# A change to a kernel

A Trainium2 kernel in Tile. Each change is traced through the code before it is run; then its result is given, and at the end why.

## The inputs

From the reference program:

~~~python
D_MODEL = 1024
BATCH = 1
SEQ = 512
DEPTH = 1
MEM_LEN = 256
HG_HEADS = 4
HG_KEY_DIM = 128
HG_VAL_DIM = 128
HG_CHUNK = 64
HG_QK = HG_HEADS * HG_KEY_DIM
HG_V = HG_HEADS * HG_VAL_DIM
SB_HEADS = 8
SB_HEAD_DIM = 64
SB_W = SB_HEADS * SB_HEAD_DIM
SB_BLOCK = 128
XA_HEADS = 4
XA_HEAD_DIM = D_MODEL // XA_HEADS
XA_W = XA_HEADS * XA_HEAD_DIM
N_GROUPS = 4
EXPERTS_PER_GROUP = 4
N_EXPERTS = N_GROUPS * EXPERTS_PER_GROUP
TOP_K_INNER = 2
EXPERT_FF = 512
IN_SPLITS = (HG_QK, HG_QK, HG_V, HG_V, SB_W, SB_W, SB_W, D_MODEL, D_MODEL)
N_IN = HG_QK * 2 + HG_V * 2 + SB_W * 3 + D_MODEL * 2
LN_EPS = 1e-5
RMS_EPS = 1e-6
DN_ALPHA = (2 * DEPTH) ** 0.25
DN_BETA = (8 * DEPTH) ** -0.25
kernel_name = "hybrid_hgrn2_stickbreaking_hmoe_deepnorm"
_drawn_inputs = setup_inputs
def setup_inputs(seed: int = 0) -> dict:
    key = jax.random.key(seed)
    ks = jax.random.split(key, 32)
    f32 = jnp.float32
    def nrm(k, shape, scale):
        return jax.random.normal(k, shape, f32) * scale
    def gain(k, shape):
        return jnp.ones(shape, f32) + 0.02 * jax.random.normal(k, shape, f32)
    return {
        "x": nrm(ks[0], (BATCH, SEQ, D_MODEL), 1.0),
        "mem": nrm(ks[1], (BATCH, MEM_LEN, D_MODEL), 1.0),
        "ln_in_g": gain(ks[2], (D_MODEL,)),
        "ln_in_b": nrm(ks[3], (D_MODEL,), 0.02),
        "w_in": nrm(ks[4], (DEPTH, D_MODEL, N_IN), D_MODEL ** -0.5),
        "hg_lb_logits": nrm(ks[5], (DEPTH + 1, HG_QK), 0.1),
        "hg_norm_g": gain(ks[6], (DEPTH, HG_VAL_DIM)),
        "w_branch_a": nrm(ks[7], (DEPTH, HG_V, D_MODEL), HG_V ** -0.5 * DN_BETA),
        "w_branch_b": nrm(ks[8], (DEPTH, SB_W, D_MODEL), SB_W ** -0.5 * DN_BETA),
        "w_mix_out": nrm(ks[9], (DEPTH, D_MODEL, D_MODEL), D_MODEL ** -0.5 * DN_BETA),
        "ln1_g": gain(ks[10], (DEPTH, D_MODEL)),
        "ln1_b": nrm(ks[11], (DEPTH, D_MODEL), 0.02),
        "xa_wq": nrm(ks[12], (DEPTH, D_MODEL, XA_W), D_MODEL ** -0.5),
        "xa_wk": nrm(ks[13], (DEPTH, D_MODEL, XA_W), D_MODEL ** -0.5),
        "xa_wv": nrm(ks[14], (DEPTH, D_MODEL, XA_W), D_MODEL ** -0.5 * DN_BETA),
        "xa_wo": nrm(ks[15], (DEPTH, XA_W, D_MODEL), XA_W ** -0.5 * DN_BETA),
        "ln2_g": gain(ks[16], (DEPTH, D_MODEL)),
        "ln2_b": nrm(ks[17], (DEPTH, D_MODEL), 0.02),
        "router_wg": nrm(ks[18], (DEPTH, D_MODEL, N_GROUPS), D_MODEL ** -0.5),
        "router_bg": nrm(ks[19], (DEPTH, N_GROUPS), 0.01),
        "router_we": nrm(ks[20], (DEPTH, D_MODEL, N_EXPERTS), D_MODEL ** -0.5),
        "router_be": nrm(ks[21], (DEPTH, N_EXPERTS), 0.01),
        "moe_w1": nrm(ks[22], (DEPTH, N_EXPERTS, D_MODEL, EXPERT_FF), D_MODEL ** -0.5),
        "moe_w3": nrm(ks[23], (DEPTH, N_EXPERTS, D_MODEL, EXPERT_FF), D_MODEL ** -0.5),
        "moe_w2": nrm(ks[24], (DEPTH, N_EXPERTS, EXPERT_FF, D_MODEL), EXPERT_FF ** -0.5 * DN_BETA),
        "ln3_g": gain(ks[25], (DEPTH, D_MODEL)),
        "ln3_b": nrm(ks[26], (DEPTH, D_MODEL), 0.02),
    }
def setup_inputs(seed=0):
    import zlib
    import numpy as np
    out = dict(_drawn_inputs(seed))
    spreads = {}
    factors = {'hg_lb_logits': 4.735,
     'hg_norm_g': 27.669,
     'router_bg': 22.019,
     'router_be': 34.094,
     'ln3_g': 21.811,
     'ln3_b': 21.869}
    for name, (base, spread) in spreads.items():
        noise = np.random.default_rng([zlib.crc32(name.encode()), seed]).standard_normal(out[name].shape)
        drawn = base * np.exp(spread * noise) if base else spread * noise
        out[name] = __import__('jax').numpy.asarray(drawn.astype(out[name].dtype))
    for name, factor in factors.items():
        out[name] = (out[name] * factor).astype(out[name].dtype)
    return out
~~~

## The kernel

This version passes the check below. Parts that the changes do not touch are left out, as marked.

~~~python
from contextlib import ExitStack
import concourse.bass as bass
import concourse.tile as tile
from concourse import mybir
from concourse._compat import with_exitstack
F32 = mybir.dt.float32
F32R = mybir.dt.float32r
BF = mybir.dt.bfloat16
I8 = mybir.dt.int8
I32 = mybir.dt.int32
AF = mybir.ActivationFunctionType
ALU = mybir.AluOpType
AX = mybir.AxisListType
P = 128
T = 512
NT = 4
D = 1024
ALPHA = 2.0 ** 0.25
class Weights:
    def __init__(self, nc, ahead):
        self.nc, self.ahead = nc, ahead
        self.src, self.raw_free, self.raw, self.parts = [], [], {}, {}
        self.out_free, self.placed, self.own = [], {}, {}
        self.loaded = self.split = 0
    def add(self, ap):
        self.src.append(ap)
        return len(self.src) - 1
    def buffers(self, raw=(), out=()):
        self.raw_free += raw
        self.out_free += out
        self.load()
    def load(self):
        while self.raw_free and self.loaded < len(self.src):
            ap, buf = self.src[self.loaded], self.raw_free.pop(0)
            self.nc.sync.dma_start(buf.rearrange("p (k n) -> p k n", n=ap.shape[-1]), ap)
            self.raw[self.loaded] = buf
            self.loaded += 1
# ... lines 38 to 54 left out
    def get(self, j):
        self.prepare(j + self.ahead)
        return self.parts[j]
    def done(self, j):
        del self.parts[j]
        if j in self.own:
            self.out_free.append(self.own.pop(j))
@with_exitstack
def tile_kernel(ctx, tc, x, mem, ln_in_g, ln_in_b, w_in, hg_lb_logits, hg_norm_g, w_branch_a, w_branch_b,
# ... lines 64 to 68 left out
    pp = ctx.enter_context(tc.tile_pool(name="pp", bufs=1))
    ps = ctx.enter_context(tc.tile_pool(name="ps", bufs=4, space=bass.MemoryType.PSUM))
    def tap(name, ap):
        if dbg and name in dbg:
            nc.sync.dma_start(dbg[name], ap)
# ... lines 74 to 76 left out
    W = Weights(nc, 2)
    def block(w, c0, nk):
        return [W.add(w[2 * q * P:(2 * q + 2) * P, c0:c0 + 512].rearrange("(k p) n -> p k n", p=P))
                for q in range(nk // 2)]
# ... lines 81 to 97 left out
    def acc():
        return ps.tile([P, 512], F32, tag="acc", name=nc.get_next_instruction_name() + "_acc")
    def msp():
        return ps.tile([P, 512], F32, tag="ms", name=nc.get_next_instruction_name() + "_ms")
    def slot(i, shape, dt=F32, name=None):
        return pp.tile(shape, dt, tag=f"slot{i}", name=name)
    def work(name, shape, dt=F32, bufs=2):
        return pp.tile(shape, dt, tag=name, bufs=bufs, name=nc.get_next_instruction_name() + name)
    xres = pp.tile([P, NT, D], F32, name="xres")
# ... lines 107 to 111 left out
    ones = pp.tile([1, P], F32, name="ones")
    nc.vector.memset(ones, 1.0)
    gb_in = pp.tile([P, 2, D], F32, tag="gb", name="gb_in")
    for i in range(4):
        a = ps.tile([P, 512], F32, tag="acc", name=f"gbacc{i}")
        nc.tensor.matmul(a, ones, gb_row.rearrange("p a d -> p (a d)")[:, i * 512:(i + 1) * 512], start=True, stop=True)
        nc.scalar.copy(gb_in[:, i // 2, (i % 2) * 512:(i % 2 + 1) * 512], a)
    def row_bcast(ap, n):
        return bass.AP(tensor=ap.tensor, offset=ap.offset, ap=[[0, P], [1, n]])
    def load_gb(g, b):
        t = pp.tile([P, 2, D], F32, tag="gb", name=nc.get_next_instruction_name() + "gb")
        nc.gpsimd.dma_start(t[:, 0], row_bcast(g, D))
        nc.gpsimd.dma_start(t[:, 1], row_bcast(b, D))
        return t[:, 0], t[:, 1]
    raws = pp.tile([P, 4, 1024], F32, name="raws")
    outs = pp.tile([P, 4, 2, 1024], F32R, name="outs")
# ... lines 128 to 130 left out
    ident = pp.tile([P, P], F32, name="ident")
    nc.gpsimd.memset(ident, 1.0)
    nc.gpsimd.affine_select(ident, ident, pattern=[[-1, P]], compare_op=ALU.is_equal, fill=0.0, base=0,
                            channel_multiplier=1)
    mhalf = pp.tile([P, 16], F32, name="mhalf")
    nc.gpsimd.memset(mhalf, -0.5)
    lbl = pp.tile([P, 2, 4], F32, name="lbl")
    for r in range(2):
        nc.gpsimd.dma_start(lbl[:, r], hg_lb_logits[r].rearrange("(h p) -> p h", p=P))
    normg = pp.tile([P, P], F32, name="normg")
    nc.gpsimd.dma_start(normg, row_bcast(hg_norm_g, P))
    masks = pp.tile([P, 7, 64], I8, name="masks")
# ... lines 143 to 147 left out
        nc.gpsimd.affine_select(mk, mk, pattern=[[-2 * m, nb], [0, m]], compare_op=ALU.is_ge, fill=0.0, base=0,
                                channel_multiplier=1)
        nc.gpsimd.affine_select(mk, mk, pattern=[[2 * m, nb], [0, m]], compare_op=ALU.is_gt, fill=0.0, base=m,
                                channel_multiplier=-1)
    def mm3(o, lh, ll, rh, rl, start, stop):
        nc.tensor.matmul(o, lh, rh, start=start, stop=False)
        nc.tensor.matmul(o, lh, rl, start=False, stop=False)
        nc.tensor.matmul(o, ll, rh, start=False, stop=stop)
    def split(hi, lo, src):
        nc.scalar.copy(hi, src)
        nc.vector.tensor_tensor(lo, src, hi.bitcast(F32), op=ALU.subtract)
    side = []
    def tick(n=1.0):
        for s in list(side):
            s[1] -= n
            while s[1] <= 0:
                try:
                    s[1] += next(s[0]) or 1
                except StopIteration:
                    side.remove(s)
                    break
    def begin(gen, wait=0):
        side.append([gen, wait])
    def finish(gen=None):
        while side:
            tick()
    def rsqrt(o, v):
        nc.gpsimd.tensor_tensor(o, v, mhalf[:, :v.shape[-1]], op=ALU.pow)
    def layer_norm(xt, gb):
        st = work("bnst", [P, 2, 6])
        for i in range(2):
            nc.vector.bn_stats(st[:, i], xt[:, i * 512:(i + 1) * 512])
        mv = work("bnmv", [P, 4])
        nc.vector.bn_aggr(mv[:, 0:2], st.rearrange("p a b -> p (a b)"))
        nc.vector.tensor_scalar(mv[:, 2:3], mv[:, 1:2], 1e-5, None, op0=ALU.add)
        rsqrt(mv[:, 3:4], mv[:, 2:3])
        nc.vector.scalar_tensor_tensor(xt, xt, mv[:, 0:1], gb[0], op0=ALU.subtract, op1=ALU.mult)
        nc.vector.scalar_tensor_tensor(xt, xt, mv[:, 3:4], gb[1], op0=ALU.mult, op1=ALU.add)
    def transposed(xt, hi, lo, t, nk=8):
        for q in range(nk // 4):
            p = msp()
            for i in range(4):
                nc.tensor.transpose(p[:, i * P:(i + 1) * P], xt[:, (4 * q + i) * P:(4 * q + i + 1) * P], ident)
            pv = p.rearrange("p (k n) -> p k n", n=P)
            split(hi[q][:, :, t * P:(t + 1) * P], lo[q][:, :, t * P:(t + 1) * P], pv)
    def piece(a, qi, qn, w, xh, xl, nk=2):
        for kk in range(nk):
            k = nk * qi + kk
            mm3(a, xh(k), xl(k), w[0][:, kk], w[1][:, kk], k == 0, k == nk * qn - 1)
    def natural(qs, xh, xl, evac, tiles=range(NT)):
        accs = [acc() for t in tiles]
        for qi, j in enumerate(qs):
            w = W.get(j)
            for t, a in zip(tiles, accs):
                piece(a, qi, len(qs), w, lambda k: xh(k, t), lambda k: xl(k, t))
                if j == qs[-1]:
                    evac(t, a)
                tick()
            W.done(j)
    def natural_major(qss, xh, xl, evac, before=None):
# ... lines 208 to 233 left out
    hTl = [slot(i + 2, [P, 4, T], F32R, name=f"hTl{i}") for i in (0, 1)]
    def cols(ts):
        return lambda k, t: ts[k // 4][:, k % 4, t * P:(t + 1) * P]
    def rows(ts):
        return lambda k: ts[k // 4][:, k % 4]
    V = slot(4, [P, NT, 512], name="hgV")
    def start_tile(t):
        transposed(xres[:, t], hTh, hTl, t)
        if t + 1 < NT:
            layer_norm(xres[:, t + 1], (gb_in[:, 0], gb_in[:, 1]))
# ... lines 244 to 247 left out
    lb = pp.tile([P, 8], F32, name="lb")
    lbm = pp.tile([P, 4], F32, name="lbm")
# ... lines 250 to 256 left out
    FF = slot(5, [P, 4, T], name="hgF")
    K = slot(7, [P, 4, T], name="hgK")
    Q = slot(8, [P, 4, T], name="hgQ")
    ST = slot(9, [P, 4, 4, P], name="hgST")
    def ev_f(h, a):
        sg = work("w2k", [P, T], bufs=7)
        nc.scalar.activation(sg, a, AF.Sigmoid)
        nc.vector.tensor_scalar(FF[:, h], sg, lb[:, 4 + h:5 + h], lb[:, h:h + 1], op0=ALU.mult, op1=ALU.add)
        nc.vector.tensor_scalar(K[:, h], FF[:, h], -1.0, 1.0, op0=ALU.mult, op1=ALU.add)
# ... lines 266 to 275 left out
    G = slot(10, [P, NT, 512], name="hgG")
    oTa_h = oTa_l = None
    def hgrn():
# ... lines 279 to 311 left out
        tc_ = pp.tile([P, 16], F32, name="tchunk")
# ... lines 313 to 316 left out
        S = None
        for c in range(4):
# ... lines 319 to 332 left out
            if c < 3:
# ... lines 334 to 345 left out
                S = S2
# ... lines 347 to 360 left out
    QS = slot(11, [P, 4, T], name="sbQ")
    KS = slot(12, [P, 4, T], name="sbK")
    VS = slot(13, [P, NT, 512], name="sbV")
    def ev_g(t, a):
        sg = work("w2k", [P, T], bufs=7)
        nc.scalar.activation(sg, a, AF.Sigmoid)
        nc.vector.tensor_tensor(sg, a, sg, op=ALU.mult)
        nc.vector.tensor_tensor(G[:, t].rearrange("p (h v) -> p h v", v=P), sg.rearrange("p (h v) -> p h v", v=P),
                                normg[:, None, :].to_broadcast([P, 4, P]), op=ALU.mult)
# ... lines 370 to 373 left out
    Y = [pp.tile([P, 4, T], F32, tag="gb", name="ya0"), None]
# ... lines 375 to 404 left out
        def turn(pr, e, b):
            if b == 0:
                AT[pr, e] = slot((4, 7)[e], [P, 4, T], name=f"sbAT{pr}{e}")
            be = wts.pop((pr, e, b))
            n = (b + 1) * P
            tp = msp()
            for j in range(b + 1):
                nc.tensor.transpose(tp[:, j * P:(j + 1) * P], be[:, j * P:(j + 1) * P], ident)
            nc.scalar.copy(AT[pr, e][:, :b + 1, b * P:n], tp[:, :n].rearrange("p (j n) -> p j n", n=P))
        def values(pr, e):
            h = 2 * pr + e
            es = slice(64 * e, 64 * e + 64)
            if e == 0:
                o[pr] = msp()
            for j in range(4):
                nc.tensor.matmul(o[pr][es, j * P:], VS[:, j, h * 64:(h + 1) * 64], AT[pr, e][:, j, j * P:],
                                 start=j == 0, stop=j == 3)
            if e == 1:
                split(oTb_h[:, pr], oTb_l[:, pr], o[pr])
# ... lines 424 to 435 left out
    for cb in range(2):
        trans(q_ba[cb], lambda k: oTa_h[:, k], lambda k: oTa_l[:, k],
              lambda m, a: nc.vector.tensor_tensor(Y[cb][:, m], Y[cb][:, m], a, op=ALU.mult))
    gt = [slot(5 + cb, [P, 4, T], name=f"gateb{cb}") for cb in range(2)]
    for cb in range(2):
        trans(q_gb[cb], rows(hTh), rows(hTl), lambda m, a: nc.scalar.activation(gt[cb][:, m], a, AF.Sigmoid))
    finish()
    tap("ma0", Y[0])
# ... lines 444 to 448 left out
    for cb in range(2):
        def ev_b(m, a):
            g = gt[cb][:, m]
            nc.vector.tensor_tensor(g, g, a, op=ALU.mult)
            nc.vector.tensor_tensor(g, g, Y[cb][:, m], op=ALU.add)
            split(mTh[cb][:, m], mTl[cb][:, m], g)
        trans(q_bb[cb], lambda k: oTb_h[:, k], lambda k: oTb_l[:, k], ev_b)
    tap("m", mTh[0].bitcast(F32))
    gb1 = load_gb(ln1_g, ln1_b)
    def residual(cb):
        def ev(t, a):
            s = xres[:, t, cb * 512:(cb + 1) * 512]
            nc.vector.scalar_tensor_tensor(s, s, ALPHA, a, op0=ALU.mult, op1=ALU.add)
        return ev
    meTh = slot(9, [P, 8, 256], F32R, name="meTh")
    meTl = slot(10, [P, 8, 256], F32R, name="meTl")
    def mem_side():
        yield 4
        for t in range(2):
            transposed(memt[:, t], [meTh[:, 0:4], meTh[:, 4:8]], [meTl[:, 0:4], meTl[:, 4:8]], t)
            yield 2
    begin(mem_side())
    natural(q_mix[0], cols(mTh), cols(mTl), residual(0))
    finish()
    def ev_mix1(c, t, a):
        residual(1)(t, a)
        layer_norm(xres[:, t], gb1)
# ... lines 476 to 483 left out
    def x1_side():
        yield 8
        for t in range(NT):
            transposed(xres[:, t], x1h, x1l, t)
            yield 4
    begin(x1_side())
    for cb in range(2):
        trans(q_k[cb], lambda k: meTh[:, k], lambda k: meTl[:, k],
              lambda m, a: split(KXh[:, 4 * cb + m], KXl[:, 4 * cb + m], a), n=256)
    def project_v(cb):
        cs = slice(cb * 512, (cb + 1) * 512)
        natural(q_v[cb], lambda k, t: meTh[:, k, t * P:(t + 1) * P], lambda k, t: meTl[:, k, t * P:(t + 1) * P],
                lambda t, a: split(VXh[:, t, cs], VXl[:, t, cs], a), tiles=range(2))
    project_v(0)
    finish()
    gb2 = load_gb(ln2_g, ln2_b)
    qT, oX = {}, {}
    def project_q(hp):
        for i in range(2):
            qT[2 * hp + i] = slot(((4, 7), (11, 12))[hp][i], [P, 2, 2, T], F32R, name=f"qX{hp}{i}")
        def ev_q(m, a):
            t = qT[2 * hp + m // 2]
            split(t[:, 0, m % 2], t[:, 1, m % 2], a)
        trans(q_xq[hp], rows(x1h), rows(x1l), ev_q)
    PT = {}
    def scores(h):
        pt = [msp(), msp()]
        for tp in range(2):
            s = msp()
            for u in range(2):
                t = 2 * tp + u
                for kk in range(2):
                    mm3(s[:, u * 256:(u + 1) * 256], qT[h][:, 0, kk, t * P:(t + 1) * P],
                        qT[h][:, 1, kk, t * P:(t + 1) * P], KXh[:, 2 * h + kk], KXl[:, 2 * h + kk], kk == 0, kk == 1)
            mx = work("xamx", [P, 8], bufs=4)
            nc.vector.tensor_reduce(mx[:, 0:2], s.rearrange("p (u m) -> p u m", u=2), op=ALU.max, axis=AX.X)
            nc.vector.tensor_scalar(mx[:, 2:4], mx[:, 0:2], -1.0 / 16, None, op0=ALU.mult)
            ex = work("w2k", [P, 512], bufs=7)
            for u in range(2):
                us = slice(u * 256, (u + 1) * 256)
                nc.scalar.activation(ex[:, us], s[:, us], AF.Exp, bias=mx[:, 2 + u:3 + u], scale=1.0 / 16,
                                     accum_out=mx[:, 4 + u:5 + u])
            nc.vector.reciprocal(mx[:, 6:8], mx[:, 4:6])
            for u in range(2):
                us = slice(u * 256, (u + 1) * 256)
                nc.vector.tensor_scalar(ex[:, us], ex[:, us], mx[:, 6 + u:7 + u], None, op0=ALU.mult)
            yield 3
            for u in range(2):
                t = 2 * tp + u
                for mc in range(2):
                    nc.tensor.transpose(pt[mc][:, t * P:(t + 1) * P], ex[:, u * 256 + mc * P:u * 256 + (mc + 1) * P],
                                        ident)
        PT[h] = []
        for mc in range(2):
# ... lines 538 to 540 left out
            PT[h].append((hi, lo))
        yield 2
    def attend(h):
        oX[h] = slot((4, 7, 11, 12)[h], [P, 2, 2, T], F32R, name=f"oX{h}")
        for vc in range(2):
            o = msp()
            c0 = h * 256 + vc * P
            for mc in range(2):
                mm3(o, VXh[:, mc, c0:c0 + P], VXl[:, mc, c0:c0 + P], *PT[h][mc], mc == 0, mc == 1)
            split(oX[h][:, 0, vc], oX[h][:, 1, vc], o)
            yield 1
    def cross(heads):
        for h in heads:
            yield from scores(h)
            yield from attend(h)
    project_q(0)
    begin(cross((0, 1)))
    project_q(1)
    finish()
    def cross2():
        yield from scores(2)
        yield from scores(3)
    begin(cross2())
    for i, j in enumerate(q_wo[0]):
        w = slot(i, [P, 2, 1024], F32R, name=f"wo{i}")
        W.placed[j] = (w[:, 0], w[:, 1])
# ... lines 567 to 572 left out
    def oc(part):
        return lambda k, t: oX[k // 2][:, part, k % 2, t * P:(t + 1) * P]
    m13 = slot(13, [P, 2 * D], name="m13")
    used = [0]
    def take(shape, dt=F32):
        n = 1
        for d in shape:
            n *= d
        w = n if dt != BF else n // 2
        t = m13[:, used[0]:used[0] + w]
        used[0] += w
        t = t if dt == F32 else t.bitcast(dt)
        names = "abc"[:len(shape)]
        if len(shape) == 1:
            return t
        return t.rearrange(f"p ({' '.join(names)}) -> p {' '.join(names)}", **{n: d for n, d in zip(names, shape)})
    wr = take([8, 20], F32)
    nc.gpsimd.dma_start(wr[:, :, 0:4], router_wg[0].rearrange("(k p) n -> p k n", p=P))
    nc.gpsimd.dma_start(wr[:, :, 4:20], router_we[0].rearrange("(k p) n -> p k n", p=P))
    rbias = take([20], F32)
    nc.gpsimd.dma_start(rbias[:, 0:4], row_bcast(router_bg, 4))
    nc.gpsimd.dma_start(rbias[:, 4:20], row_bcast(router_be, 16))
    w4 = take([4], F32)
    nc.gpsimd.iota(w4, pattern=[[-1, 4]], base=4, channel_multiplier=0, allow_small_or_imprecise_dtypes=True)
    off_row = take([1], F32)
    nc.gpsimd.iota(off_row, pattern=[[0, 1]], base=0, channel_multiplier=1, allow_small_or_imprecise_dtypes=True)
    slots_b = take([P], BF)
    nc.gpsimd.iota(slots_b, pattern=[[1, P]], base=0, channel_multiplier=0, allow_small_or_imprecise_dtypes=True)
    ones_b = take([P], BF)
    nc.gpsimd.memset(ones_b, 1.0)
    tri_b = take([P], BF)
    nc.gpsimd.memset(tri_b, 1.0)
    nc.gpsimd.affine_select(tri_b, tri_b, pattern=[[1, P]], compare_op=ALU.is_gt, fill=0.0, base=0,
                            channel_multiplier=-1)
    cols_b = take([NT, 16, 8], BF)
    nc.gpsimd.iota(cols_b[:, :, :, 0], pattern=[[0, NT], [0, 16]], base=0, channel_multiplier=1,
                   allow_small_or_imprecise_dtypes=True)
    nc.gpsimd.iota(cols_b[:, :, :, 1], pattern=[[P, NT], [0, 16]], base=0, channel_multiplier=0,
                   allow_small_or_imprecise_dtypes=True)
    nc.gpsimd.memset(cols_b[:, :, :, 2], -4096.0)
    nc.gpsimd.memset(cols_b[:, :, :, 7], 0.0)
    W.buffers([s[:, i] for s in [slot(i, [P, 2, D], name=f"ring{i}") for i in (5, 6, 9)] for i in range(2)])
    x2T = slot(10, [P, 2, 8, P], name="x2T")
    x2d = tc.dram_tile([T, D], F32, name="x2d")
    yd = tc.dram_tile([2 * T, D], F32, name="yd")
    NE = 16
    M12 = take([NT, 2, NE], F32)
    Mb = take([NT, NE], BF)
    pm = take([NT, NE], F32)
    rt = {}
    def route_in(t):
        nc.gpsimd.dma_start(x2d[t * P:(t + 1) * P], xres[:, t])
        for q in range(2):
            p = msp()
            for i in range(4):
                nc.tensor.transpose(p[:, i * P:(i + 1) * P], xres[:, t, (4 * q + i) * P:(4 * q + i + 1) * P], ident)
            nc.scalar.copy(x2T[:, t % 2, 4 * q:4 * q + 4].rearrange("p k n -> p (k n)"), p)
    rtp = {}
    def route_scores(t):
        p = rtp[t] = msp()
        for k in range(8):
            nc.tensor.matmul(p[:, 0:20], x2T[:, t % 2, k], wr[:, k], start=k == 0, stop=k == 7)
    def first_max(oh, v, mx, tmp, m2):
        n = v.shape[1]
        nc.vector.tensor_reduce(mx, v, op=ALU.max, axis=AX.X)
        nc.vector.tensor_tensor(tmp, v, mx[:, :, None].to_broadcast([P, n, 4]), op=ALU.is_equal)
        nc.vector.tensor_tensor(tmp, tmp, w4[:, None, :].to_broadcast([P, n, 4]), op=ALU.mult)
        nc.vector.tensor_reduce(m2, tmp, op=ALU.max, axis=AX.X)
        nc.vector.tensor_tensor(oh, tmp, m2[:, :, None].to_broadcast([P, n, 4]), op=ALU.is_equal)
    def route_choose(t):
        s = rt[t] = work("rts", [P, 9, 20])
        L, tmp, oh, oh2 = (s[:, i].rearrange("p (j k) -> p j k", k=4) for i in (0, 1, 2, 3))
        mx, m2 = s[:, 4, 0:5], s[:, 4, 8:13]
        nc.vector.tensor_tensor(s[:, 0], rtp[t][:, 0:20], rbias, op=ALU.add)
        nc.vector.tensor_reduce(mx, L, op=ALU.max, axis=AX.X)
        nc.vector.tensor_tensor(L, L, mx[:, :, None].to_broadcast([P, 5, 4]), op=ALU.subtract)
        nc.scalar.activation(s[:, 0], s[:, 0], AF.Exp)
        nc.vector.tensor_reduce(mx, L, op=ALU.add, axis=AX.X)
        nc.vector.reciprocal(mx, mx)
        nc.vector.tensor_tensor(L, L, mx[:, :, None].to_broadcast([P, 5, 4]), op=ALU.mult)
        first_max(oh, L, s[:, 5, 0:5], tmp, m2)
        nc.vector.scalar_tensor_tensor(s[:, 0], s[:, 2], -2.0, s[:, 0], op0=ALU.mult, op1=ALU.add)
        first_max(oh2[:, 1:5], L[:, 1:5], s[:, 5, 6:10], tmp[:, 1:5], m2[:, 1:5])
        gh = s[:, 2, 0:4, None].to_broadcast([P, 4, 4])
        for r, o in ((0, oh), (1, oh2)):
            nc.vector.tensor_tensor(M12[:, t, r].rearrange("p (j k) -> p j k", k=4), gh, o[:, 1:5], op=ALU.mult)
        nc.vector.tensor_tensor(Mb[:, t], M12[:, t, 0], M12[:, t, 1], op=ALU.add)
    ohs = {}
    def route_place(t):
        p = msp()
        for u in range(t):
            nc.tensor.matmul(p[:, 0:NE], ones_b, Mb[:, u], start=u == 0, stop=False)
        nc.tensor.matmul(p[:, 0:NE], tri_b, Mb[:, t], start=t == 0, stop=True)
        nc.vector.scalar_tensor_tensor(pm[:, t], p[:, 0:NE], 1.0, Mb[:, t], op0=ALU.add, op1=ALU.mult)
        nc.vector.tensor_scalar(pm[:, t], pm[:, t], -1.0, None, op0=ALU.add)
        for e in range(2):
            if t == 0:
                ohs[e] = work("sbk", [P, NT, P], BF)
            one_hot(e, t)
    def one_hot(e, t):
        nc.vector.tensor_scalar(ohs[e][:, t], slots_b, pm[:, t, e:e + 1], None, op0=ALU.is_equal)
    def route_gates(t):
        s = rt[t]
        nc.vector.tensor_tensor(s[:, 6, 0:4], s[:, 5, 1:5], s[:, 5, 6:10], op=ALU.add)
        nc.vector.reciprocal(s[:, 6, 0:4], s[:, 6, 0:4])
        nc.vector.tensor_tensor(s[:, 6, 4:8], s[:, 5, 1:5], s[:, 6, 0:4], op=ALU.mult)
        nc.vector.tensor_tensor(s[:, 6, 8:12], s[:, 5, 6:10], s[:, 6, 0:4], op=ALU.mult)
        nc.vector.tensor_scalar(s[:, 6, 4:12], s[:, 6, 4:12], s[:, 5, 0:1], None, op0=ALU.mult)
        g = [s[:, 7, 0:NE], s[:, 8, 0:NE]]
        for r in range(2):
            nc.vector.tensor_tensor(g[r].rearrange("p (j k) -> p j k", k=4),
                                    M12[:, t, r].rearrange("p (j k) -> p j k", k=4),
                                    s[:, 6, 4 + 4 * r:8 + 4 * r, None].to_broadcast([P, 4, 4]), op=ALU.mult)
        nc.vector.tensor_tensor(g[0], g[0], g[1], op=ALU.add)
        both, first = (s[:, i].rearrange("p (j k) -> p j k", k=4)[:, 1:5] for i in (2, 3))
        nc.vector.tensor_tensor(both, s[:, 2].rearrange("p (j k) -> p j k", k=4)[:, 1:5], first, op=ALU.add)
        first_max(first, both, s[:, 6, 12:16], s[:, 1].rearrange("p (j k) -> p j k", k=4)[:, 1:5], s[:, 6, 16:20])
        nc.vector.tensor_tensor(both, both, first, op=ALU.subtract)
        nc.vector.tensor_tensor(cols_b[:, t, :, 3].rearrange("p (j k) -> p j k", k=4), both,
                                s[:, 2, 0:4, None].to_broadcast([P, 4, 4]), op=ALU.mult)
        for i in range(3):
            nc.vector.tensor_copy(cols_b[:, t, :, 4 + i], g[i % 2])
            if i < 2:
                nc.vector.tensor_tensor(g[(i + 1) % 2], g[i % 2], cols_b[:, t, :, 4 + i], op=ALU.subtract)
    gidx = take([NE], I32)
    sidx = take([NE], I32)
    gate = take([NE], F32)
    slf = take([3, NE])
    def rows_of(info, g, red):
        nc.vector.tensor_reduce(red, info[:, :, 0:3], op=ALU.add, axis=AX.X)
        nc.vector.tensor_scalar(g, red, 4096.0, None, op0=ALU.add)
    def outs_of(info, s, w, red, f):
        nc.vector.scalar_tensor_tensor(f, info[:, :, 3], float(T), red, op0=ALU.mult, op1=ALU.add)
        nc.vector.tensor_scalar(red, red, 0.0, off_row, op0=ALU.is_equal, op1=ALU.mult)
        nc.vector.scalar_tensor_tensor(s, f, 4096.0, red, op0=ALU.add, op1=ALU.add)
        nc.vector.tensor_reduce(w, info[:, :, 4:7], op=ALU.add, axis=AX.X)
    def sums(p, oh, col, c0, c1):
        for t in range(NT):
            nc.tensor.matmul(p[:, c0:c1], oh[:, t], col(t)[:, c0:c1], start=t == 0, stop=t == NT - 1)
    def dispatch(e):
        oh = ohs[e] = work("sbk", [P, NT, P], BF)
        for t in range(NT):
            one_hot(e, t)
        p = msp()
        sums(p, oh, lambda t: cols_b[:, t, e], 0, 7)
        info, es = p[:, 0:8].unsqueeze(1), slice(e, e + 1)
        rows_of(info, gidx[:, es], slf[:, 0, es])
        outs_of(info, sidx[:, es], gate[:, es], slf[:, 0, es], slf[:, 1, es])
    xy = slot(8, [P, 2, D], name="xy")
    xg, ys = xy[:, 0], xy[:, 1]
    nc.gpsimd.memset(xg, 0.0)
    def gather(e):
        nc.gpsimd.indirect_dma_start(out=xg, out_offset=None, in_=x2d[:, :],
                                     in_offset=bass.IndirectOffsetOnAxis(ap=gidx[:, e:e + 1], axis=0),
                                     bounds_check=T - 1, oob_is_err=False)
    def route(t):
        route_in(t)
        yield 1
        route_scores(t)
        yield 1
        route_choose(t)
        yield 3
        route_place(t)
        route_gates(t)
    def ev_wo(c, t, a):
        residual(c)(t, a)
        if c == 1:
            layer_norm(xres[:, t], gb2)
            if t < NT - 1:
                begin(route(t), 6)
    natural_major(q_wo, oc(0), oc(1), ev_wo)
    tap("x2", xres)
    finish()
    def more_ring(tags):
        for i in tags:
            r = slot(i, [P, 2, D], name=f"ring{i}")
            W.buffers([r[:, 0], r[:, 1]])
    more_ring((0, 1, 2, 3, 4, 11, 12))
    t = NT - 1
    route_in(t)
    route_scores(t)
    route_choose(t)
    route_place(t)
    early = [msp(), msp()]
    for e in range(2):
        sums(early[e], ohs[e], lambda t: cols_b[:, t, e], 0, 3)
        rows_of(early[e][:, 0:8].unsqueeze(1), gidx[:, e:e + 1], slf[:, 0, e:e + 1])
        if e == 0:
            gather(e)
    route_gates(t)
    for e in range(2):
        sums(early[e], ohs[e], lambda t: cols_b[:, t, e], 3, 7)
        es = slice(e, e + 1)
        outs_of(early[e][:, 0:8].unsqueeze(1), sidx[:, es], gate[:, es], slf[:, 0, es], slf[:, 1, es])
    more_ring((10,))
    W.buffers([xres[:, t] for t in range(NT)])
    gbr = pp.tile([P, 2, D], F32, tag="gb", name="ringgb")
    W.buffers([gbr[:, 0], gbr[:, 1]])
    xgT = slot(7, [P, 2, 8, P], F32R, name="xgT")
    def scatter(y, idx):
        nc.gpsimd.indirect_dma_start(out=yd[:, :], out_offset=bass.IndirectOffsetOnAxis(ap=idx, axis=0),
                                     in_=y, in_offset=None, bounds_check=2 * T - 1, oob_is_err=False)
    def turn_in(e):
        t = xgT
        for q in range(2):
            p = msp()
            for i in range(4):
                nc.tensor.transpose(p[:, i * P:(i + 1) * P], xg[:, (4 * q + i) * P:(4 * q + i + 1) * P], ident)
            split(t[:, 0, 4 * q:4 * q + 4], t[:, 1, 4 * q:4 * q + 4], p.rearrange("p (k n) -> p k n", n=P))
    turn_in(0)
    gather(1)
    hT = {}
    def up(e, qs):
        a = acc()
        for qi, j in enumerate(qs):
            piece(a, qi, 4, W.get(j), lambda k: xgT[:, 0, k], lambda k: xgT[:, 1, k])
            W.done(j)
            tick()
        return a
    def hidden(e):
        a = up(e, q_w1[e])
        sl = work("w2k", [P, T], bufs=7)
        nc.scalar.activation(sl, a, AF.Silu)
        b = up(e, q_w3[e])
        nc.vector.tensor_tensor(sl, sl, b, op=ALU.mult)
        return sl
    def turn_hidden(e, h):
        p = msp()
        for i in range(4):
            nc.tensor.transpose(p[:, i * P:(i + 1) * P], h[:, i * P:(i + 1) * P], ident)
        hT[e] = (work("w2k", [P, T], F32R, bufs=7), work("w2k", [P, T], F32R, bufs=7))
        split(*hT[e], p)
    def down(e):
        a = [acc(), acc()]
        hh, hl = hT.pop(e)
        for k, j in enumerate(q_w2[e]):
            wh, wl = W.get(j)
            for n in range(2):
                ns = slice(n * 512, (n + 1) * 512)
                mm3(a[n], hh[:, k * P:(k + 1) * P], hl[:, k * P:(k + 1) * P], wh[:, 0, ns], wl[:, 0, ns], k == 0,
                    k == 3)
# ... lines 814 to 818 left out
    def dispatch_side():
        for e in range(2, NE):
            dispatch(e)
            yield 8
    iota16 = take([NE])
    nc.gpsimd.iota(iota16, pattern=[[1, NE]], base=0, channel_multiplier=0, allow_small_or_imprecise_dtypes=True)
    blk = take([4, NE, 3])
    ev, bv, fl, cum = (blk[:, i] for i in range(4))
    nc.gpsimd.iota(ev, pattern=[[1, NE], [0, 3]], base=0, channel_multiplier=0, allow_small_or_imprecise_dtypes=True)
    nc.gpsimd.iota(bv, pattern=[[0, NE], [P, 3]], base=P, channel_multiplier=0, allow_small_or_imprecise_dtypes=True)
    nth = take([8])
    nc.gpsimd.iota(nth, pattern=[[1, 8]], base=1, channel_multiplier=0, allow_small_or_imprecise_dtypes=True)
    listed = take([2, 8])
    more = take([10], I32)
    def list_blocks():
        p = msp()
        for t in range(NT):
            nc.tensor.matmul(p[:, 0:NE], ones_b, Mb[:, t], start=t == 0, stop=t == NT - 1)
        cnt = work("rtL", [P, NE])
        nc.vector.tensor_copy(cnt, p[:, 0:NE])
        nc.vector.tensor_tensor(fl, cnt[:, :, None].to_broadcast([P, NE, 3]), bv, op=ALU.is_gt)
        f1, c1 = fl.rearrange("p a b -> p (a b)"), cum.rearrange("p a b -> p (a b)")
        nc.vector.tensor_tensor_scan(c1, f1, f1, 0.0, ALU.add, ALU.bypass)
        nc.vector.tensor_copy(more[:, 8:9], c1[:, 47:48])
        w = work("w2k", [P, 8, 48], bufs=7)
        hit = work("w2k", [P, 8, 48], bufs=7)
        nc.vector.tensor_tensor(hit, c1[:, None, :].to_broadcast([P, 8, 48]),
                                nth[:, :, None].to_broadcast([P, 8, 48]), op=ALU.is_equal)
        nc.vector.tensor_tensor(hit, hit, f1[:, None, :].to_broadcast([P, 8, 48]), op=ALU.mult)
        for i, v in enumerate((ev, bv)):
            nc.vector.tensor_tensor(w, hit, v.rearrange("p a b -> p (a b)")[:, None, :].to_broadcast([P, 8, 48]),
                                    op=ALU.mult)
            nc.vector.tensor_reduce(listed[:, i], w, op=ALU.add, axis=AX.X)
    def more_blocks():
        n = nc.values_load(more[0:1, 8:9], min_val=0, max_val=7)
        with tc.If(n > 0):
            with tc.For_i(0, n):
                one_block()
    def one_block():
        nc.vector.tensor_copy(more[:, 0:1], listed[:, 0, 0:1])
        e = nc.sync.value_load(more[0:1, 0:1], min_val=0, max_val=NE - 1)
        eq = pp.tile([P, NE], F32, name="ob_eq", tag="rtL", bufs=2)
        nc.vector.tensor_scalar(eq, iota16, listed[:, 0, 0:1], None, op0=ALU.is_equal)
        xo, xoT, *g2 = W.raw_free[:4]
        t3 = work("w2k", [P, NT, 8, NE], bufs=7)
        nc.vector.tensor_tensor(t3[:, :, 0], pm, eq[:, None, :].to_broadcast([P, NT, NE]), op=ALU.mult)
        nc.vector.tensor_tensor(t3[:, :, 1], Mb, eq[:, None, :].to_broadcast([P, NT, NE]), op=ALU.mult)
        nc.vector.tensor_tensor(t3[:, :, 0], t3[:, :, 0], t3[:, :, 1], op=ALU.add)
        po = work("ob64", [P, 64], bufs=1)
        nc.vector.tensor_reduce(po[:, 0:4], t3[:, :, 0], op=ALU.add, axis=AX.X)
        nc.vector.tensor_scalar(po[:, 0:4], po[:, 0:4], -1.0, listed[:, 1, 0:1], op0=ALU.add, op1=ALU.subtract)
        nc.vector.tensor_tensor(t3, cols_b.rearrange("p t e c -> p t c e"),
                                eq[:, None, None, :].to_broadcast([P, NT, 8, NE]), op=ALU.mult)
        nc.vector.tensor_reduce(po[:, 16:48].rearrange("p (t c) -> p t c", c=8), t3, op=ALU.add, axis=AX.X)
        cb = work("oh2", [P, NT, 8], BF, bufs=1)
        nc.vector.tensor_copy(cb, po[:, 16:48].rearrange("p (t c) -> p t c", c=8))
        oh = work("sbk", [P, NT, P], BF)
        for t in range(NT):
            nc.vector.tensor_scalar(oh[:, t], slots_b, po[:, t:t + 1], None, op0=ALU.is_equal)
        p = msp()
        sums(p, oh, lambda t: cb[:, t], 0, 7)
        ix = work("obx", [P, 2], I32, bufs=1)
        info = p[:, 0:8].unsqueeze(1)
        rows_of(info, ix[:, 0:1], po[:, 8:9])
        outs_of(info, ix[:, 1:2], po[:, 4:5], po[:, 8:9], po[:, 9:10])
        nc.gpsimd.memset(xo, 0.0)
        nc.gpsimd.indirect_dma_start(out=xo, out_offset=None, in_=x2d[:, :],
                                     in_offset=bass.IndirectOffsetOnAxis(ap=ix[:, 0:1], axis=0),
                                     bounds_check=T - 1, oob_is_err=False)
        for q in range(2):
            p = msp()
            for i in range(4):
                nc.tensor.transpose(p[:, i * P:(i + 1) * P], xo[:, (4 * q + i) * P:(4 * q + i + 1) * P], ident)
            nc.scalar.copy(xoT[:, q * 512:(q + 1) * 512], p)
        n = 0
        def fetch(src):
            nonlocal n
            w = g2[n % 2]
            n += 1
            nc.sync.dma_start(w.rearrange("p (k n) -> p k n", n=src.shape[-1]), src)
            return w
        def dyn(w, r0, r1):
            return w[0, bass.ds(e, 1), r0:r1].rearrange("e (k p) n -> p (e k) n", p=P)
        hs = []
        for w in (moe_w1, moe_w3):
            a = acc()
            for q in range(4):
                b = fetch(dyn(w, 2 * q * P, (2 * q + 2) * P))
                for kk in range(2):
                    k = 2 * q + kk
                    nc.tensor.matmul(a, xoT[:, k * P:(k + 1) * P], b[:, kk * 512:(kk + 1) * 512], start=k == 0,
                                     stop=k == 7)
            hs.append(a)
# ... lines 912 to 915 left out
        for i in range(4):
            nc.tensor.transpose(p[:, i * P:(i + 1) * P], h[:, i * P:(i + 1) * P], ident)
        ht = work("w2k", [P, T], bufs=7)
        nc.scalar.copy(ht, p)
        a = [acc(), acc()]
        for k in range(4):
            b = fetch(dyn(moe_w2, k * P, (k + 1) * P))
            for j in range(2):
                nc.tensor.matmul(a[j], ht[:, k * P:(k + 1) * P], b[:, j * 512:(j + 1) * 512], start=k == 0, stop=k == 3)
        for j in range(2):
            nc.scalar.activation(xo[:, j * 512:(j + 1) * 512], a[j], AF.Copy, scale=po[:, 4:5])
        scatter(xo, ix[:, 1:2])
        nx = work("ob64", [P, 64], bufs=1)
        nc.vector.tensor_copy(nx[:, 0:14].rearrange("p (a b) -> p a b", a=2), listed[:, :, 1:8])
        nc.vector.tensor_copy(listed[:, :, 0:7], nx[:, 0:14].rearrange("p (a b) -> p a b", a=2))
    begin(dispatch_side())
    for e in range(NE):
# ... lines 933 to 943 left out
        turn_hidden(e, h)
    free = list(W.raw_free)
    zs, gs, y0 = free[0:4], free[4:6], free[6:10]
    for i, v in enumerate((ln3_g, ln3_b)):
        nc.sync.dma_start(gs[i], row_bcast(v, D))
    for t in range(NT):
# ... lines 950 to 961 left out
_INS = ['x', 'mem', 'ln_in_g', 'ln_in_b', 'w_in', 'hg_lb_logits', 'hg_norm_g', 'w_branch_a', 'w_branch_b',
        'w_mix_out', 'ln1_g', 'ln1_b', 'xa_wq', 'xa_wk', 'xa_wv', 'xa_wo', 'ln2_g', 'ln2_b', 'router_wg',
        'router_bg', 'router_we', 'router_be', 'moe_w1', 'moe_w3', 'moe_w2', 'ln3_g', 'ln3_b']
_OUTS = [((1, 512, 1024), 'float32')]
def kernel(**inputs):
# ... lines 967 to 970 left out
    from concourse.bass_utils import run_bass_kernel_spmd as _run
    nc = _bacc.Bacc("TRN2", target_bir_lowering=False, num_devices=1)
    arrays, args = {}, []
    for name in _INS:
        a = _np.ascontiguousarray(inputs[name])
        arrays[f"in_{name}_dram"] = a
        args.append(nc.dram_tensor(f"in_{name}_dram", a.shape, _mybir.dt.from_np(a.dtype), kind="ExternalInput").ap())
    for i, (shape, dtype) in enumerate(_OUTS):
        dt = _mybir.dt.from_np(_np.dtype(dtype))
        args.append(nc.dram_tensor(f"out_{i}_dram", shape, dt, kind="ExternalOutput").ap())
    with _tile.TileContext(nc) as tc:
        tile_kernel(tc, *args)
    r = _run(nc, [arrays], core_ids=[0])
    got = tuple(r.results[0][f"out_{i}_dram"] for i in range(len(_OUTS)))
    return got[0]
~~~

## The check

Each version is built for the chip and then run in the instruction-level simulator with its race detector on. The run must end, and the outputs must be finite and agree with the reference within bounds. A version can fail by a data race, a semaphore race, a deadlock, NaN or inf, wrong values, a read of memory that it has not written, or a refusal by the build. The simulator fills memory that was never written with NaN and refuses most reads of bytes that still belong to an earlier tile. Tile gives a tile its slot at its first write; tiles of one tag take their slots in the order in which the code first writes them, while other ready work may be reordered; a deadlock over slots is found when the kernel is built.

## Change 1, to the kernel above

~~~diff
--- before.py
+++ after.py
@@ -582,7 +582,7 @@
         t = m13[:, used[0]:used[0] + w]
         used[0] += w
         t = t if dt == F32 else t.bitcast(dt)
-        names = "abc"[:len(shape)]
+        names = "abcd"[:len(shape)]
         if len(shape) == 1:
             return t
         return t.rearrange(f"p ({' '.join(names)}) -> p {' '.join(names)}", **{n: d for n, d in zip(names, shape)})
@@ -597,7 +597,7 @@
     off_row = take([1], F32)
     nc.gpsimd.iota(off_row, pattern=[[0, 1]], base=0, channel_multiplier=1, allow_small_or_imprecise_dtypes=True)
     slots_b = take([P], BF)
-    nc.gpsimd.iota(slots_b, pattern=[[1, P]], base=0, channel_multiplier=0, allow_small_or_imprecise_dtypes=True)
+    nc.gpsimd.iota(slots_b, pattern=[[1, P]], base=1, channel_multiplier=0, allow_small_or_imprecise_dtypes=True)
     ones_b = take([P], BF)
     nc.gpsimd.memset(ones_b, 1.0)
     tri_b = take([P], BF)
@@ -616,84 +616,100 @@
     x2d = tc.dram_tile([T, D], F32, name="x2d")
     yd = tc.dram_tile([2 * T, D], F32, name="yd")
     NE = 16
-    M12 = take([NT, 2, NE], F32)
     Mb = take([NT, NE], BF)
     pm = take([NT, NE], F32)
-    rt = {}
+    logits = take([NT, 5, 4])
+    rw = take([6, NT, 5, 4])
+    rmx = take([3, NT, 5])
     def route_in(t):
         nc.gpsimd.dma_start(x2d[t * P:(t + 1) * P], xres[:, t])
         for q in range(2):
             p = msp()
             for i in range(4):
                 nc.tensor.transpose(p[:, i * P:(i + 1) * P], xres[:, t, (4 * q + i) * P:(4 * q + i + 1) * P], ident)
-            nc.scalar.copy(x2T[:, t % 2, 4 * q:4 * q + 4].rearrange("p k n -> p (k n)"), p)
+            o = x2T[:, t % 2, 4 * q:4 * q + 4].rearrange("p k n -> p (k n)")
+            if q == 0:
+                nc.scalar.copy(o, p)
+            else:
+                nc.vector.tensor_copy(o, p)
     rtp = {}
     def route_scores(t):
         p = rtp[t] = msp()
         for k in range(8):
             nc.tensor.matmul(p[:, 0:20], x2T[:, t % 2, k], wr[:, k], start=k == 0, stop=k == 7)
+    def route_logits(t):
+        nc.vector.tensor_tensor(logits[:, t], rtp[t][:, 0:20].rearrange("p (j k) -> p j k", k=4),
+                                rbias.rearrange("p (j k) -> p j k", k=4), op=ALU.add)
     def first_max(oh, v, mx, tmp, m2):
-        n = v.shape[1]
+        b = [P] + list(v.shape[1:])
         nc.vector.tensor_reduce(mx, v, op=ALU.max, axis=AX.X)
-        nc.vector.tensor_tensor(tmp, v, mx[:, :, None].to_broadcast([P, n, 4]), op=ALU.is_equal)
-        nc.vector.tensor_tensor(tmp, tmp, w4[:, None, :].to_broadcast([P, n, 4]), op=ALU.mult)
+        nc.vector.tensor_tensor(tmp, v, mx.unsqueeze(3).to_broadcast(b), op=ALU.is_equal)
+        nc.vector.tensor_tensor(tmp, tmp, w4[:, None, None, :].to_broadcast(b), op=ALU.mult)
         nc.vector.tensor_reduce(m2, tmp, op=ALU.max, axis=AX.X)
-        nc.vector.tensor_tensor(oh, tmp, m2[:, :, None].to_broadcast([P, n, 4]), op=ALU.is_equal)
-    def route_choose(t):
-        s = rt[t] = work("rts", [P, 9, 20])
-        L, tmp, oh, oh2 = (s[:, i].rearrange("p (j k) -> p j k", k=4) for i in (0, 1, 2, 3))
-        mx, m2 = s[:, 4, 0:5], s[:, 4, 8:13]
-        nc.vector.tensor_tensor(s[:, 0], rtp[t][:, 0:20], rbias, op=ALU.add)
-        nc.vector.tensor_reduce(mx, L, op=ALU.max, axis=AX.X)
-        nc.vector.tensor_tensor(L, L, mx[:, :, None].to_broadcast([P, 5, 4]), op=ALU.subtract)
-        nc.scalar.activation(s[:, 0], s[:, 0], AF.Exp)
-        nc.vector.tensor_reduce(mx, L, op=ALU.add, axis=AX.X)
-        nc.vector.reciprocal(mx, mx)
-        nc.vector.tensor_tensor(L, L, mx[:, :, None].to_broadcast([P, 5, 4]), op=ALU.mult)
-        first_max(oh, L, s[:, 5, 0:5], tmp, m2)
-        nc.vector.scalar_tensor_tensor(s[:, 0], s[:, 2], -2.0, s[:, 0], op0=ALU.mult, op1=ALU.add)
-        first_max(oh2[:, 1:5], L[:, 1:5], s[:, 5, 6:10], tmp[:, 1:5], m2[:, 1:5])
-        gh = s[:, 2, 0:4, None].to_broadcast([P, 4, 4])
-        for r, o in ((0, oh), (1, oh2)):
-            nc.vector.tensor_tensor(M12[:, t, r].rearrange("p (j k) -> p j k", k=4), gh, o[:, 1:5], op=ALU.mult)
-        nc.vector.tensor_tensor(Mb[:, t], M12[:, t, 0], M12[:, t, 1], op=ALU.add)
+        nc.vector.tensor_tensor(oh, tmp, m2.unsqueeze(3).to_broadcast(b), op=ALU.is_equal)
+    def rtile(i, ts):
+        return rw[:, i, ts]
+    def experts(x):
+        return x.rearrange("p t (j k) -> p t j k", k=4)
+    def route_choose(ts):
+        L, tmp, oh, oh2, both = logits[:, ts], rtile(0, ts), rtile(1, ts), rtile(2, ts), rtile(3, ts)
+        n = L.shape[1]
+        flat = lambda x: x.rearrange("p t j k -> p (t j k)")
+        first_max(oh, L, rmx[:, 0, ts], tmp, rmx[:, 2, ts])
+        nc.vector.scalar_tensor_tensor(flat(both), flat(oh), -3.0e38, flat(L), op0=ALU.mult, op1=ALU.add)
+        first_max(oh2[:, :, 1:5], both[:, :, 1:5], rmx[:, 1, ts, 1:5], tmp[:, :, 1:5], rmx[:, 2, ts, 1:5])
+        nc.vector.tensor_tensor(both[:, :, 1:5], oh[:, :, 1:5], oh2[:, :, 1:5], op=ALU.add)
+        gh = oh[:, :, 0, :, None].to_broadcast([P, n, 4, 4])
+        nc.vector.tensor_tensor(experts(Mb[:, ts]), both[:, :, 1:5], gh, op=ALU.mult)
     ohs = {}
-    def route_place(t):
+    def route_place(ts):
         p = msp()
-        for u in range(t):
-            nc.tensor.matmul(p[:, 0:NE], ones_b, Mb[:, u], start=u == 0, stop=False)
-        nc.tensor.matmul(p[:, 0:NE], tri_b, Mb[:, t], start=t == 0, stop=True)
-        nc.vector.scalar_tensor_tensor(pm[:, t], p[:, 0:NE], 1.0, Mb[:, t], op0=ALU.add, op1=ALU.mult)
-        nc.vector.tensor_scalar(pm[:, t], pm[:, t], -1.0, None, op0=ALU.add)
+        n = ts.stop - ts.start
+        for t in range(ts.start, ts.stop):
+            o = p[:, (t - ts.start) * NE:(t - ts.start + 1) * NE]
+            for u in range(t):
+                nc.tensor.matmul(o, ones_b, Mb[:, u], start=u == 0, stop=False)
+            nc.tensor.matmul(o, tri_b, Mb[:, t], start=t == 0, stop=True)
+        nc.vector.scalar_tensor_tensor(pm[:, ts], p[:, 0:n * NE].rearrange("p (t e) -> p t e", e=NE), 1.0, Mb[:, ts],
+                                       op0=ALU.add, op1=ALU.mult)
         for e in range(2):
-            if t == 0:
+            if ts.start == 0:
                 ohs[e] = work("sbk", [P, NT, P], BF)
-            one_hot(e, t)
+            for t in range(ts.start, ts.stop):
+                one_hot(e, t)
     def one_hot(e, t):
         nc.vector.tensor_scalar(ohs[e][:, t], slots_b, pm[:, t, e:e + 1], None, op0=ALU.is_equal)
-    def route_gates(t):
-        s = rt[t]
-        nc.vector.tensor_tensor(s[:, 6, 0:4], s[:, 5, 1:5], s[:, 5, 6:10], op=ALU.add)
-        nc.vector.reciprocal(s[:, 6, 0:4], s[:, 6, 0:4])
-        nc.vector.tensor_tensor(s[:, 6, 4:8], s[:, 5, 1:5], s[:, 6, 0:4], op=ALU.mult)
-        nc.vector.tensor_tensor(s[:, 6, 8:12], s[:, 5, 6:10], s[:, 6, 0:4], op=ALU.mult)
-        nc.vector.tensor_scalar(s[:, 6, 4:12], s[:, 6, 4:12], s[:, 5, 0:1], None, op0=ALU.mult)
-        g = [s[:, 7, 0:NE], s[:, 8, 0:NE]]
-        for r in range(2):
-            nc.vector.tensor_tensor(g[r].rearrange("p (j k) -> p j k", k=4),
-                                    M12[:, t, r].rearrange("p (j k) -> p j k", k=4),
-                                    s[:, 6, 4 + 4 * r:8 + 4 * r, None].to_broadcast([P, 4, 4]), op=ALU.mult)
-        nc.vector.tensor_tensor(g[0], g[0], g[1], op=ALU.add)
-        both, first = (s[:, i].rearrange("p (j k) -> p j k", k=4)[:, 1:5] for i in (2, 3))
-        nc.vector.tensor_tensor(both, s[:, 2].rearrange("p (j k) -> p j k", k=4)[:, 1:5], first, op=ALU.add)
-        first_max(first, both, s[:, 6, 12:16], s[:, 1].rearrange("p (j k) -> p j k", k=4)[:, 1:5], s[:, 6, 16:20])
-        nc.vector.tensor_tensor(both, both, first, op=ALU.subtract)
-        nc.vector.tensor_tensor(cols_b[:, t, :, 3].rearrange("p (j k) -> p j k", k=4), both,
-                                s[:, 2, 0:4, None].to_broadcast([P, 4, 4]), op=ALU.mult)
+    def route_gates(ts):
+        L, tmp, oh, oh2, both, g1 = logits[:, ts], rtile(0, ts), rtile(1, ts), rtile(2, ts), rtile(3, ts), rtile(4, ts)
+        first, g2 = rtile(5, ts), both
+        n = L.shape[1]
+        b4, b5 = [P, n, 4, 4], [P, n, 5, 4]
+        gh = oh[:, :, 0, :, None].to_broadcast(b4)
+        first_max(first[:, :, 1:5], both[:, :, 1:5], rmx[:, 2, ts, 1:5], tmp[:, :, 1:5], rmx[:, 2, ts, 1:5])
+        nc.vector.tensor_tensor(first[:, :, 1:5], both[:, :, 1:5], first[:, :, 1:5], op=ALU.subtract)
+        nc.vector.tensor_tensor(cols_b[:, ts, :, 3].rearrange("p t (j k) -> p t j k", k=4), first[:, :, 1:5], gh,
+                                op=ALU.mult)
+        nc.vector.tensor_tensor(tmp, L, rmx[:, 0, ts].unsqueeze(3).to_broadcast(b5), op=ALU.subtract)
+        nc.scalar.activation(tmp.rearrange("p t j k -> p (t j k)"), tmp.rearrange("p t j k -> p (t j k)"), AF.Exp)
+        nc.vector.tensor_reduce(rmx[:, 2, ts], tmp, op=ALU.add, axis=AX.X)
+        nc.vector.tensor_tensor(first[:, :, 1:5], tmp[:, :, 1:5], oh2[:, :, 1:5], op=ALU.mult)
+        nc.vector.tensor_reduce(rmx[:, 1, ts, 1:5], first[:, :, 1:5], op=ALU.add, axis=AX.X)
+        nc.vector.tensor_scalar(rmx[:, 0, ts, 1:5], rmx[:, 1, ts, 1:5], 1.0, None, op0=ALU.add)
+        nc.vector.tensor_tensor(rmx[:, 0, ts, 1:5], rmx[:, 0, ts, 1:5],
+                                rmx[:, 2, ts, 0:1].to_broadcast([P, n, 4]), op=ALU.mult)
+        nc.vector.reciprocal(rmx[:, 0, ts, 1:5], rmx[:, 0, ts, 1:5])
+        nc.vector.tensor_tensor(rmx[:, 1, ts, 1:5], rmx[:, 1, ts, 1:5], rmx[:, 0, ts, 1:5], op=ALU.mult)
+        for r, (o, g) in enumerate(((oh, g1), (oh2, g2))):
+            nc.vector.tensor_tensor(g[:, :, 1:5], o[:, :, 1:5], rmx[:, r, ts, 1:5].unsqueeze(3).to_broadcast(b4),
+                                    op=ALU.mult)
+        nc.vector.tensor_tensor(g1[:, :, 1:5], g1[:, :, 1:5], g2[:, :, 1:5], op=ALU.add)
+        nc.vector.tensor_tensor(g1[:, :, 1:5], g1[:, :, 1:5], gh, op=ALU.mult)
+        g = [g1[:, :, 1:5], g2[:, :, 1:5]]
         for i in range(3):
-            nc.vector.tensor_copy(cols_b[:, t, :, 4 + i], g[i % 2])
+            c = experts(cols_b[:, ts, :, 4 + i])
+            nc.vector.tensor_copy(c, g[i % 2])
             if i < 2:
-                nc.vector.tensor_tensor(g[(i + 1) % 2], g[i % 2], cols_b[:, t, :, 4 + i], op=ALU.subtract)
+                nc.vector.tensor_tensor(g[(i + 1) % 2], g[i % 2], c, op=ALU.subtract)
     gidx = take([NE], I32)
     sidx = take([NE], I32)
     gate = take([NE], F32)
@@ -729,11 +745,15 @@
         route_in(t)
         yield 1
         route_scores(t)
-        yield 1
-        route_choose(t)
-        yield 3
-        route_place(t)
-        route_gates(t)
+        yield 2
+        route_logits(t)
+        if t == 1:
+            yield 2
+            ts = slice(0, 2)
+            route_choose(ts)
+            yield 3
+            route_place(ts)
+            route_gates(ts)
     def ev_wo(c, t, a):
         residual(c)(t, a)
         if c == 1:
@@ -747,19 +767,25 @@
         for i in tags:
             r = slot(i, [P, 2, D], name=f"ring{i}")
             W.buffers([r[:, 0], r[:, 1]])
-    more_ring((0, 1, 2, 3, 4, 11, 12))
+    more_ring((0, 1))
     t = NT - 1
     route_in(t)
     route_scores(t)
-    route_choose(t)
-    route_place(t)
+    route_logits(t)
+    ts = slice(2, 4)
+    route_choose(ts)
+    route_place(ts)
     early = [msp(), msp()]
     for e in range(2):
         sums(early[e], ohs[e], lambda t: cols_b[:, t, e], 0, 3)
         rows_of(early[e][:, 0:8].unsqueeze(1), gidx[:, e:e + 1], slf[:, 0, e:e + 1])
         if e == 0:
             gather(e)
-    route_gates(t)
+    hold = slot(2, [P, 2, D], name="ring2")
+    nc.vector.memset(hold[:, 0, 0:1], 0.0)
+    W.buffers([hold[:, 0], hold[:, 1]])
+    more_ring((3, 4, 11, 12))
+    route_gates(ts)
     for e in range(2):
         sums(early[e], ohs[e], lambda t: cols_b[:, t, e], 3, 7)
         es = slice(e, e + 1)
@@ -862,11 +888,9 @@
         xo, xoT, *g2 = W.raw_free[:4]
         t3 = work("w2k", [P, NT, 8, NE], bufs=7)
         nc.vector.tensor_tensor(t3[:, :, 0], pm, eq[:, None, :].to_broadcast([P, NT, NE]), op=ALU.mult)
-        nc.vector.tensor_tensor(t3[:, :, 1], Mb, eq[:, None, :].to_broadcast([P, NT, NE]), op=ALU.mult)
-        nc.vector.tensor_tensor(t3[:, :, 0], t3[:, :, 0], t3[:, :, 1], op=ALU.add)
         po = work("ob64", [P, 64], bufs=1)
         nc.vector.tensor_reduce(po[:, 0:4], t3[:, :, 0], op=ALU.add, axis=AX.X)
-        nc.vector.tensor_scalar(po[:, 0:4], po[:, 0:4], -1.0, listed[:, 1, 0:1], op0=ALU.add, op1=ALU.subtract)
+        nc.vector.tensor_scalar(po[:, 0:4], po[:, 0:4], listed[:, 1, 0:1], None, op0=ALU.subtract)
         nc.vector.tensor_tensor(t3, cols_b.rearrange("p t e c -> p t c e"),
                                 eq[:, None, None, :].to_broadcast([P, NT, 8, NE]), op=ALU.mult)
         nc.vector.tensor_reduce(po[:, 16:48].rearrange("p (t c) -> p t c", c=8), t3, op=ALU.add, axis=AX.X)
~~~

### Trace

1. The hunks in order.
 (a) `take` names become "abcd", so 4-dim shapes are allowed.
 (b) `slots_b` iota base goes from 0 to 1.
 (c) `M12` and `rt` go; `logits`, `rw` and `rmx` are carved from `m13`. `route_in` copies its second half on VectorE. `route_logits` is new. `first_max`, `route_choose`, `route_place` and `route_gates` work on a slice of tiles; tag "rts" disappears.
 (d) `route` yields differently and chooses for tiles 0 and 1 together.
 (e) The tail handles `slice(2, 4)`. Ring slots 0 and 1 come first, then slot 2 with a memset, then 3, 4, 11, 12, all ahead of the last gates.
 (f) `one_block` drops the Mb term and the -1.

2. Does `m13` still hold everything? It has 2048 words. The takes are wr 160, rbias 20, w4 4, off_row 1, three BF [P] vectors 64 each (192), cols_b 512/2 = 256, Mb 32, pm 64: 729. New: logits 80, rw 6·80 = 480, rmx 60, giving 1349. Then gidx, sidx and gate 48, slf 48, iota16 16, blk 192, nth 8, listed 16, more 10: 1687. That is below 2048. The 4-name rearrange is `p (a b c d) -> p a b c d`, with sizes zipped to four names.

3. The position encoding. `pm[:, ts]` is now `(p + 1) * Mb`, so a token ranked r in its expert holds r+1 and a non-member holds 0. `slots_b` runs 1..128, exact in bf16. In `one_hot`, rank 0 meets slot value 1, rank 127 meets 128, and 0 matches nothing. `dispatch` uses the same `one_hot`. In `one_block`, `po = sum(pm*eq) - bv` with bv 128, 256 or 384: rank 128 gives 129-128 = 1, the first slot; a non-member gives a negative value. The old form added Mb and subtracted 1, which cancel for a member; both terms are replaced consistently. `t3[:, :, 1]` is no longer prewritten, but only `t3[:, :, 0]` is reduced before `nc.vector.tensor_tensor(t3, cols_b...` writes the whole tile. No unwritten read arises.

4. Are `logits` written before `route_choose(slice(0, 2))`? Route 0 writes `logits[:, 0]` after delays 6+1+2, route 1 chooses after 6+1+2+2. Route 0 is begun when `ev_wo` sees t=0; `natural_major` is partly left out, so the visit order of tiles is not printed. Given tiles in ascending order, route 0 is no later in `side` and `tick` subtracts the same n from each, so route 0's write precedes. Route 2 stops after its logits, and `finish()` drains it before the tail computes `logits[:, 3]` and calls `route_choose(slice(2, 4))`. Both halves are complete.

5. Could the longer hold of `rtp[t]` over `yield 2` exhaust the four "ms" banks? The holders are at most routes 0, 1 and 2: three tiles. `route_in` and `route_place` use tiles evacuated by code that follows without a yield. `scores` holds its `pt` pair across yields, but `oc` reads every `oX` in `natural_major`, so the cross heads are past by the time `ev_wo` runs at c == 1. Three held plus one transient is four, and each held tile is freed by one VectorE add needing only `rbias`. No later-issued instruction is needed to free an earlier slot. In the tail `early` holds two, and `route_gates` takes no PSUM.

6. `route_choose` for n = 2. `L` is [P,2,5,4]; `rmx[:, 0, ts]` is [P,2,5], `unsqueeze(3)` gives [P,2,5,1], broadcast to [P,2,5,4]. Every operand has three free dims at most; `t3` in `one_block` also works on three free dims. The second pick uses `flat(oh)*-3.0e38 + flat(L)`: the winner goes to about -3e38, finite in fp32, and the others keep exact L. The flattening is legal because the tile slice of `rw` or `logits` is contiguous (stride 20 = 5·4). `oh2` is written only at 1:5 and read only at 1:5. `both` is written in full by the flat instruction, then 1:5 becomes `oh + oh2`. `gh` is `oh[:, :, 0, :, None]`, [P,2,4,1] to [P,2,4,4]: group one-hot against expert. Mb is 0/1 with two ones per row.

 Choosing on logits instead of softmax values keeps the order, since softmax is monotone in each row.

7. `route_place` puts two groups into one bank: columns 0:16 and 16:32. For ts=(0,2): t=0 issues tri with start and stop; t=1 issues ones·Mb0 with start, then tri·Mb1. For ts=(2,4): t=2 has two ones matmuls and tri, t=3 has three and tri. Does the second start spoil the first group's sums? The Trainium skill (PSUM — Partial Sum Buffer) states that `first_mm` clears bits over the bank, not data, and cleared bytes stay readable by VectorE. The first group is closed by then and nothing accumulates there again, so both values are intact. The output `pm[:, ts]` is [P,2,16] against a contiguous 32-column view; one input is PSUM, the other SBUF.

8. `route_gates`, buffer by buffer. `first_max(first[..], both[..], rmx[2], tmp, rmx[2])` shares mx and m2: mx is last read in the `is_equal` before m2 is written, so Tile's ordering keeps it right. `first = both - first` leaves the higher-index choice; times `gh` it becomes column 3, as before. `tmp = exp(L - rmx[0])` uses the maxima from `route_choose`, not yet overwritten. `rmx[2]` gets row sums, `rmx[1]` gets e2 through `oh2`. Then `rmx[0] = 1/((1+e2)·groupsum)` and `rmx[1] = e2·rmx[0]`. The old gate was groupprob·p1/(p1+p2), and groupprob of the winner is 1/groupsum, so the values agree. The denominator is at least 1, so no inf appears.

 `g2` aliases `both`, whose last use as a mask was the column 3 subtraction. The split: column 4 takes bf16(g1), g2 = g1 - column 4, column 5 takes g2, g1 = g2 - column 5, column 6 takes g1. `first[..., 0]` and `g1[..., 0]` are neither written nor read.

9. The one-hot tiles. `ohs[0]` and `ohs[1]` take both "sbk" buffers at ts.start == 0, fill t=0,1 then, and t=2,3 in the tail. `sums` over four tiles comes after that, reading columns 0:3, set by iota and memset, and later 3:7 after `route_gates(ts)`. The second `start` in each `early` bank clears bits, but columns 0:3 were already consumed by `rows_of`, with `slf` keeping the sum. Then `dispatch(2)` waits for the release of `ohs[0]`.

10. The ring. Slot 2's last printed tenant there is `wo2`; `hold` has its first write in the memset on VectorE, which must wait for `wo2`'s readers in `natural_major`, all earlier. `W.buffers` then DMAs over `hold[:, 0]`, a write after write on one tile that Tile orders. SP may stall behind that memset, but does any VectorE work ahead of it need a later SP load? `route_in` stores from gpsimd, the scores need `wr`, loaded by gpsimd, and no `W.get` lies between. No cycle forms. `prepare` is partly left out; the buffers still enter `raw_free` and the loads in one sequence, and the reordering only moves issue points.

11. `route_in` on VectorE copies PSUM to SBUF at fp32, to the q=1 half of `x2T`; both halves precede the matmuls. Is anything dangling on `M12` or `rt`? No printed line uses either; lines 814–818 and 933–943 are unseen.

12. Weighing: no fault follows from the printed lines. The riskiest new access is the two-group bank in `route_place`, closed by each group stopping before the next starts, so only bits are cleared. Next is the memset hold in slot 2, closed by step 10. Remaining doubt lies in builder acceptance of the 4-dim views. The forecast is that the version passes.

Verdict before the run: it passes the check (chance of passing: 86 in 100).

### Result

The version passed the check.

## Why change 1 passed

A near version read memory that it had not written, or went out of bounds:

~~~text
RuntimeError: Attempt to read data for sbuf tensor m13_4520 (id: 249) accessed memory that's potentially conflicting with
  - VXh_3426 (line 103, id: 198)
~~~

From that version to this one:

~~~diff
--- before.py
+++ after.py
@@ -693,5 +693,5 @@
         nc.scalar.activation(tmp.rearrange("p t j k -> p (t j k)"), tmp.rearrange("p t j k -> p (t j k)"), AF.Exp)
         nc.vector.tensor_reduce(rmx[:, 2, ts], tmp, op=ALU.add, axis=AX.X)
-        nc.vector.tensor_tensor(first, tmp, oh2, op=ALU.mult)
+        nc.vector.tensor_tensor(first[:, :, 1:5], tmp[:, :, 1:5], oh2[:, :, 1:5], op=ALU.mult)
         nc.vector.tensor_reduce(rmx[:, 1, ts, 1:5], first[:, :, 1:5], op=ALU.add, axis=AX.X)
         nc.vector.tensor_scalar(rmx[:, 0, ts, 1:5], rmx[:, 1, ts, 1:5], 1.0, None, op0=ALU.add)
~~~

The easiest place to break is the partial writing of `oh2`. `route_choose` fills it only through `first_max(oh2[:, :, 1:5], both[:, :, 1:5], ...)`, so its group column 0 holds no data of `m13`. The line that keeps this right is `nc.vector.tensor_tensor(first[:, :, 1:5], tmp[:, :, 1:5], oh2[:, :, 1:5], op=ALU.mult)`: it reads only the four written expert groups.

The near version differs in that line alone: `nc.vector.tensor_tensor(first, tmp, oh2, op=ALU.mult)`. Of its two inputs, `tmp` is written over all five groups by the subtraction of `rmx[:, 0, ts]` and the `Exp`. That leaves `oh2[:, :, 0]`. The message reports a read of the `m13` tensor that conflicts with `VXh`. `oh2` is part of `rw`, taken from `m13`, so the unwritten bytes likely still belonged to `VXh`; the message names the tensor, not the operand.

The deciding rule comes from the check as stated and from the message: most reads of bytes that still belong to an earlier tile are refused, and this one was. The extra product was never used, since the following `tensor_reduce` reads `first[:, :, 1:5]`.

The simulator passed the rest; the chip was not run.

The trace in hindsight. The forecast was right. Step 6 decided it: "`oh2` is written only at 1:5 and read only at 1:5", which agrees with all its uses: the `both` sum, the product into `first`, and `o[:, :, 1:5]`. Step 8 adds that `first[..., 0]` is not read. Step 12 ranked the two-group PSUM bank as riskiest, while the near run failed at the column that step 6 had closed. The count of 1687 words of 2048 in `m13` recounts.

The pass settles, for the build and simulator, acceptance of the 4-dim views, the `hold` memset order and the held `rtp` banks. Steps 4, 5 and 10 leaned partly on left-out lines of `natural_major`, `scores` and `prepare`.

To carry over. When per-tile scratch becomes views carved from a reused slot, list which columns of each view are written and check that every read stays inside them, even where the extra results are discarded.
